# A change to a kernel

A Trainium2 kernel in Tile. Each change is traced through the code before it is run; then its result is given, and at the end why.

## The inputs

From the reference program:

~~~python
D_MODEL = 1024
BATCH = 1
SEQ = 128
DEPTH = 2
DEC_BATCH = 1
DEC_SEQ = 1024
PAST_LEN = 128
GRID_W = 64
HEAD_DIM = 64
N_ATT_HEADS = 4
ATT_WIDTH = N_ATT_HEADS * 2 * HEAD_DIM
N_FOURIER_GROUPS = 4
FOURIER_GROUP_DIM = 64
FOURIER_WIDTH = N_FOURIER_GROUPS * FOURIER_GROUP_DIM
N_GMLP_HEADS = 4
GMLP_HEAD_DIM = 64
GMLP_WIDTH = N_GMLP_HEADS * GMLP_HEAD_DIM
CHUNK = 128
MIX_WIDTH = ATT_WIDTH + FOURIER_WIDTH + GMLP_WIDTH
IN_WIDTH = 4 * ATT_WIDTH + 2 * FOURIER_WIDTH + 3 * GMLP_WIDTH
ROPE_THETA = 10000.0
DEEPNORM_ALPHA = (2.0 * DEPTH) ** 0.25
DEEPNORM_BETA = (8.0 * DEPTH) ** -0.25
LN_EPS = 1e-5
RMS_EPS = 1e-5
BLOCK_Q = 128
kernel_name = 'hybrid_diffattn_fnet_gmlp_flow_step'
_drawn_inputs = setup_inputs
def setup_inputs(seed: int = 0) -> dict:
    key = jax.random.key(seed)
    ks = jax.random.split(key, 20)
    f32 = jnp.float32
    def nrm(k, shape, s):
        return jax.random.normal(k, shape, f32) * s
    return {
        'x_prompt': nrm(ks[0], (BATCH, SEQ, D_MODEL), 1.0),
        'x_sample': nrm(ks[1], (DEC_BATCH, DEC_SEQ, D_MODEL), 1.0),
        'c': nrm(ks[2], (DEC_BATCH, D_MODEL), 1.0),
        'cache_k': nrm(ks[3], (DEC_BATCH, DEPTH, N_ATT_HEADS, PAST_LEN, 2 * HEAD_DIM), 1.0),
        'cache_v': nrm(ks[4], (DEC_BATCH, DEPTH, N_ATT_HEADS, PAST_LEN, 2 * HEAD_DIM), 1.0),
        'c_ctx': nrm(ks[5], (D_MODEL,), 1.0),
        'w_ada': nrm(ks[6], (DEPTH, D_MODEL, 3 * D_MODEL), D_MODEL ** -0.5),
        'b_ada': nrm(ks[7], (DEPTH, 3 * D_MODEL), 0.02),
        'w_in': nrm(ks[8], (DEPTH, D_MODEL, IN_WIDTH), D_MODEL ** -0.5),
        'w_out': nrm(ks[9], (DEPTH, MIX_WIDTH, D_MODEL), DEEPNORM_BETA * MIX_WIDTH ** -0.5),
        'lam_q1': nrm(ks[10], (DEPTH, HEAD_DIM), 0.1),
        'lam_k1': nrm(ks[11], (DEPTH, HEAD_DIM), 0.1),
        'lam_q2': nrm(ks[12], (DEPTH, HEAD_DIM), 0.1),
        'lam_k2': nrm(ks[13], (DEPTH, HEAD_DIM), 0.1),
        'subln_w': 1.0 + nrm(ks[14], (DEPTH, 2 * HEAD_DIM), 0.02),
        'fourier_w': nrm(ks[15], (DEPTH, N_FOURIER_GROUPS, FOURIER_GROUP_DIM, FOURIER_GROUP_DIM), FOURIER_GROUP_DIM ** -0.5),
        'gmlp_ws': nrm(ks[16], (DEPTH, N_GMLP_HEADS, CHUNK, CHUNK), CHUNK ** -0.5),
        'gmlp_bs': nrm(ks[17], (DEPTH, N_GMLP_HEADS, CHUNK), 0.02),
        'ln_g': 1.0 + nrm(ks[18], (DEPTH, D_MODEL), 0.02),
        'ln_b': nrm(ks[19], (DEPTH, D_MODEL), 0.02),
    }
def setup_inputs(seed=0):
    import zlib
    import numpy as np
    out = dict(_drawn_inputs(seed))
    spreads = {}
    factors = {'cache_k': 6.319,
     'cache_v': 5.984,
     'lam_q1': 8.0,
     'lam_k1': 8.0,
     'lam_q2': 5.034,
     'lam_k2': 4.164,
     'subln_w': 8.0,
     'gmlp_bs': 8.0}
    for name, (base, spread) in spreads.items():
        noise = np.random.default_rng([zlib.crc32(name.encode()), seed]).standard_normal(out[name].shape)
        drawn = base * np.exp(spread * noise) if base else spread * noise
        out[name] = __import__('jax').numpy.asarray(drawn.astype(out[name].dtype))
    for name, factor in factors.items():
        out[name] = (out[name] * factor).astype(out[name].dtype)
    return out
~~~

## The kernel

This version passes the check below. Parts that the changes do not touch are left out, as marked.

~~~python
import math
from contextlib import ExitStack
import numpy as np
import concourse.bass as bass
import concourse.tile as tile
from concourse import mybir
from concourse._compat import with_exitstack
F32 = mybir.dt.float32
F32R = mybir.dt.float32r
AF = mybir.ActivationFunctionType
ALU = mybir.AluOpType
AX = mybir.AxisListType
D = 1024
L = 2
H = 4
SEQ_S = 1024
SEQ_P = 128
NT = 9
TOK = 1152
CH = 384
KT = 8
ALPHA = (2.0 * L) ** 0.25
LN_EPS = 1e-5
RMS_EPS = 1e-5
LAM_INIT = [0.8 - 0.6 * math.exp(-0.3 * l) for l in range(L)]
SWAP = [k ^ 16 for k in range(32)]
PACE = 2
SHARE = [1, 1, 1, 1]
EARLY, LATE = 200, 0
MODS_POOL = (1, 5)
MHEAD = 2
MFILL = 500
START_X = (1, 2, 0, 1, 1, 1, 1, 2)
START_W = (0, 0, 1, 2, 0, 0, 0, 0)
H_POOL = ()
AFF = 3
NACT = ()
NEARLY = 6
SPLIT = ()
FILL = [1500, 1500, 1700, 3000]
U_Q, U_K, U_V, U_G, U_F, U_GF, U_U, U_VM, U_GM = 0, 4, 8, 12, 16, 18, 20, 22, 24
X_TAGS = {"wr": ("wraw", "woraw", "wada", "tabr", "mr", "ba"), "z": ("zz", "sh", "gt", "vT", "gmt", "gmg", "fot", "vs", "bd", "pqp", "ws", "kc", "vc", "Pp", "modacc"), "Q": ("Q", "bdr", "wsr", "h32"),
          "sq": ("sq", "wft", "dftp", "msq", "bds", "cb", "cs4")}
X_BUFS = {"wr": 2, "z": 3, "Q": 2, "sq": 3, "X": 2}
X_TAGS = {n: t for t, names in X_TAGS.items() for n in names}
def f(ap):
    return ap.bitcast(F32)
@with_exitstack
def backbone_step(ctx, tc, xs, xp, cT, w_ada, b_ada, w_in, w_out, ckT, cv, lamv, wf, wsT, bsT,
                  ln_g, ln_b, cst, rope, dft, y_s, y_p, new_k, new_v):
    nc = tc.nc
    pe, dve, act, pool, sp = nc.tensor, nc.vector, nc.scalar, nc.gpsimd, nc.sync
    cp = ctx.enter_context(tc.tile_pool(name="cp", bufs=1))
    hp = ctx.enter_context(tc.tile_pool(name="hp", bufs=1))
    wp = ctx.enter_context(tc.tile_pool(name="wp", bufs=3))
    bp = ctx.enter_context(tc.tile_pool(name="bp", bufs=1))
    st = ctx.enter_context(tc.tile_pool(name="st", bufs=4))
    ps = ctx.enter_context(tc.tile_pool(name="ps", bufs=1, space=bass.MemoryType.PSUM))
    dr = ctx.enter_context(tc.tile_pool(name="dr", bufs=1, space=bass.MemoryType.DRAM))
    def psS(shape=(128, 3, 512), name="S"):
        return ps.tile(list(shape), F32, name=name, tag="S", bufs=2)
    def psM(shape=(128, 512), name="mm"):
        return ps.tile(list(shape), F32, name=name, tag="mm", bufs=2)
    def tW(shape, name="w", dt=F32R):
        return wp.tile(list(shape), dt, name=name, tag="W", bufs=3)
    def tX(shape, name="x", dt=F32):
        tag = X_TAGS.get(name, "X")
        return wp.tile(list(shape), dt, name=name, tag=tag, bufs=X_BUFS[tag])
    def tB(tag, shape, name, dt=F32R):
        return bp.tile(list(shape), dt, name=name, tag=tag, bufs=2)
    def tR(shape=(128, TOK), name="r", dt=F32):
        return bp.tile(list(shape), dt, name=name, tag="R", bufs=3)
    def tP(shape=(128, TOK), name="p", dt=F32):
        return bp.tile(list(shape), dt, name=name, tag="P", bufs=3)
    def tA(shape=(128, 2, NT, 256), name="a", dt=F32R):
        return bp.tile(list(shape), dt, name=name, tag="A", bufs=1)
    def small(shape, name, bufs=3, dt=F32):
        return st.tile(list(shape), dt, name=name, tag=name, bufs=bufs)
    cs = cp.tile([128, 256], F32, name="cs")
    sp.dma_start(cs, cst[:, 0:256])
    ident, onesm = cs[:, 0:128], cs[:, 128:256]
    rp = cp.tile([128, 2, SEQ_S], F32, name="rp")
    epsr = cp.tile([128, 1], F32, name="epsr")
    halfn = cp.tile([128, 1], F32, name="halfn")
    dve.memset(epsr, RMS_EPS)
    dve.memset(halfn, -0.5)
    sel2 = cp.tile([128, 2, 2], F32, name="sel2")
    dve.memset(sel2, 0.0)
    for c in range(2):
        dve.memset(sel2[:, c, c:c + 1], 1.0)
    csil = cp.tile([128, KT, 2], F32, name="csil")
    cs4 = tX([128, KT, 4], "cs4", F32R)
    cb = tX([128, 34], "cb")
    modT = [cp.tile([128, 2, KT, 2], F32, name=f"modT{l}") for l in range(L)]
    gate_d = dr.tile([L, 2, D], F32, name="gate_d")
    x1_d = [dr.tile([128, D], F32, name=f"x1_{t}") for t in range(NT)]
    mix_d = [dr.tile([128, NT, 6, 128], F32, name=f"mix_{l}") for l in range(L)]
    neglam = cp.tile([128, L], F32, name="neglam")
    subs = cp.tile([128, L], F32, name="subs")
    def silu_c():
        sp.dma_start(cb, cT)
        c_in = cb[:, 0:16]
        e = tX([128, KT * 2], "gt")
        t = act.activation(e, c_in, AF.Tanh, scale=0.5)
        with tc.issue_after(t.ins):
            act.preload_act_table_set("natural_log_exp_and_others")
        dve.tensor_scalar(e, e, 0.5, 0.5, op0=ALU.mult, op1=ALU.add)
        c2 = csil.rearrange("p k c -> p (k c)")
        dve.tensor_tensor(c2, c_in, e, op=ALU.mult)
        dve.tensor_copy(cs4[:, :, 0:2], csil)
        dve.tensor_tensor(cs4[:, :, 2:4], csil, f(cs4[:, :, 0:2]), op=ALU.subtract)
    def small_consts():
        lt = tB("K", [128, 512], "lamt", F32)
        sp.dma_start(lt, lamv.partition_broadcast(128))
        pr = tB("V", [128, 256], "lamp", F32)
        dve.tensor_tensor(pr, lt[:, 0:256], lt[:, 256:512], op=ALU.mult)
        s = tX([128, 4], "gt")
        dve.tensor_reduce(s, pr.rearrange("p (a d) -> p a d", a=4), axis=AX.X, op=ALU.add)
        act.activation(s, s, AF.Exp)
        for l in range(L):
            dve.scalar_tensor_tensor(neglam[:, l:l + 1], s[:, L + l:L + l + 1], -LAM_INIT[l], s[:, l:l + 1],
                                     op0=ALU.add, op1=ALU.subtract)
            dve.tensor_scalar(subs[:, l:l + 1], cb[:, 32 + l:33 + l], -0.5 * (1.0 - LAM_INIT[l]), None, op0=ALU.mult)
    def mods_bias(l, part):
        ba = tX([2, D], "ba")
        sp.dma_start(ba, b_ada[l, part * D:(part + 1) * D].partition_broadcast(2))
        return ba
    def mods_finish(l, part, acc, ba):
        for n in range(2):
            dve.tensor_tensor(ba[:, n * 512:(n + 1) * 512], acc[n], ba[:, n * 512:(n + 1) * 512], op=ALU.add)
        if part == 2:
            sp.dma_start(gate_d[l], ba)
            return
        pt = psM((128, KT, 2), "modt")
        for kt in range(KT):
            pe.transpose(pt[:, kt, :], ba[:, kt * 128:(kt + 1) * 128], ident[0:2, 0:2])
        if part == 1:
            dve.tensor_scalar(modT[l][:, 1], pt, 1.0, None, op0=ALU.add)
        else:
            dve.tensor_copy(modT[l][:, 0], pt)
    def mods(l, part):
        acc = [tX([128, D], "macc") for _ in range(2)]
        for kt in range(KT):
# ... lines 144 to 157 left out
        for n in range(2):
            for c in range(2):
                pe.matmul(mres[:, n], lhsT=sel2[:, c], rhs=acc[c][:, n * 512:(n + 1) * 512], start=c == 0, stop=c == 1)
        mods_finish(l, part, [mres[:, n] for n in range(2)], ba)
        yield 1000
    def norm_stats(src):
        bs = small([128, 2, 6], "bns")
        for i in range(2):
            dve.bn_stats(bs[:, i], src[:, i * 512:(i + 1) * 512])
        mv = small([128, 2], "mv")
        dve.bn_aggr(mv, bs)
        rs = small([128, 2], "rs")
        dve.tensor_scalar(rs[:, 0:1], mv[:, 1:2], LN_EPS, None, op0=ALU.add)
        pool.tensor_tensor(rs[:, 1:2], rs[:, 0:1], halfn, op=ALU.pow)
        return mv[:, 0:1], rs[:, 1:2]
    def normalize(dst, src, on_act=False):
        mu, rstd = norm_stats(src)
        if on_act:
            nb = small([128, 1], "nb")
            dve.scalar_tensor_tensor(nb, mu, -1.0, rstd, op0=ALU.mult, op1=ALU.mult)
            act.activation(dst, src, AF.Identity, bias=nb, scale=rstd)
        else:
            dve.tensor_scalar(dst, src, mu, rstd, op0=ALU.subtract, op1=ALU.mult)
    def load_x0(t):
        if t in (5, 6, 8):
            xn = tX((128, D), "x0") if t == 5 else tB("K" if t == 6 else "V", (128, D), "x0", F32)
        else:
            xn = (tR if t % 2 else tP)((128, D), "x0")
        sp.dma_start(xn, xp if t == 8 else xs[t * 128:(t + 1) * 128])
        return xn
    Hc = {}
    def new_h():
        for c in range(3):
            Hc[c] = hp.tile([128, 2, KT, CH], F32R, name=f"H{c}", tag=f"H{c}", bufs=1)
    def make_h(l, t, xn):
        cnd = 1 if t == 8 else 0
        c, o = t // 3, (t % 3) * 128
        for half in range(2):
            ks = slice(half * 4, half * 4 + 4)
            h32 = tX([128, 4, 128], "h32")
            pt = psS((128, 4, 128), "xt")
            for j in range(4):
                kt = half * 4 + j
                pe.transpose(pt[:, j, :], xn[:, kt * 128:(kt + 1) * 128], ident)
            for j in range(4):
                kt = half * 4 + j
                sc, sh = modT[l][:, 1, kt, cnd:cnd + 1], modT[l][:, 0, kt, cnd:cnd + 1]
                if half == 0 or l:
                    act.activation(h32[:, j], pt[:, j], AF.Identity, bias=sh, scale=sc)
                else:
                    dve.tensor_scalar(h32[:, j], pt[:, j], sc, sh, op0=ALU.mult, op1=ALU.add)
            hi, lo = Hc[c][:, 0, ks, o:o + 128], Hc[c][:, 1, ks, o:o + 128]
            act.activation(hi, h32, AF.Copy)
            pool.tensor_tensor(lo, h32, f(hi), op=ALU.subtract)
    def make_h_pair(l, c, kp, xs3):
        h32 = tX([128, 2, CH], "h32")
        if c == 1 and kp % 2 == 0:
            pts = [psM((128, CH), "xt") for _ in range(2)]
        else:
            pt = psS((128, 2, 512), "xt")
            pts = [pt[:, 0, :CH], pt[:, 1, :CH]]
        for j in range(2):
            kt = 2 * kp + j
            pt = pts[j]
            for i, xn in enumerate(xs3):
                pe.transpose(pt[:, i * 128:(i + 1) * 128], xn[:, kt * 128:(kt + 1) * 128], ident)
            for cnd, sl in ((0, slice(0, 256 if c == 2 else CH)), (1, slice(256, CH))):
                if cnd == 0 or c == 2:
                    sc, sh = modT[l][:, 1, kt, cnd:cnd + 1], modT[l][:, 0, kt, cnd:cnd + 1]
                    if j and c >= AFF:
                        dve.tensor_scalar(h32[:, j, sl], pt[:, sl], sc, sh, op0=ALU.mult, op1=ALU.add)
                    else:
                        act.activation(h32[:, j, sl], pt[:, sl], AF.Identity, bias=sh, scale=sc)
        ks = slice(2 * kp, 2 * kp + 2)
        hi, lo = Hc[c][:, 0, ks], Hc[c][:, 1, ks]
        act.activation(hi, h32, AF.Copy)
        (pool if c * 4 + kp in H_POOL else dve).tensor_tensor(lo, h32, f(hi), op=ALU.subtract)
    def start(proj):
        raw = [hp.tile([128, 3, KT, 256], F32, name="wa", tag=f"H{c}", bufs=1) for c in (1, 2)]
        raw.append(tA((128, 2, KT, 256), "wa", F32))
        raw = [r[:, i] for r in raw for i in range(r.shape[1])]
        xn = []
        Hc[0] = hp.tile([128, 2, KT, CH], F32R, name="H0", tag="H0", bufs=1)
        z = psS(name="z")
        def project(q):
            for kt in (2 * q, 2 * q + 1):
                for i in range(3):
                    for n, (a, b) in enumerate(((0, 0), (0, 1), (1, 0))):
                        pe.matmul(z[:, i, :CH], lhsT=proj.w[i][:, a, kt, :], rhs=Hc[0][:, b, kt, :],
                                  start=kt == 0 and n == 0, stop=kt == KT - 1 and n == 2)
        for q in range(4):
            cols = slice(q * 256, q * 256 + 256)
            for part in (1, 0):
# ... lines 251 to 258 left out
                        normalize(xn[-1], xn[-1], on_act=len(xn) in NACT)
                for _ in range(START_W[b]):
                    proj.load_to(proj.loaded, "wraw2" if proj.loaded else "wraw")
                n = 4 if b in SPLIT else 2
                acc = psM((n, 256), "macc")
                if b in SPLIT:
                    for hf in range(2):
                        hl = tB("KV"[hf], (128, 2, 4, 256), "was")
                        split(hl[:, 0], hl[:, 1], w[:, 4 * hf:4 * hf + 4], dve)
                        for e, m in ((0, 4), (1, 2)):
                            for k in range(4):
                                kt = 4 * hf + k
                                pe.matmul(acc[0:m], lhsT=cs4[:, kt, 0:m], rhs=hl[:, e, k],
                                          start=kt == e == 0, stop=e == 1 and kt == KT - 1)
                else:
                    for kt in range(KT):
                        pe.matmul(acc, lhsT=csil[:, kt, :], rhs=w[:, kt], start=kt == 0, stop=kt == KT - 1)
                sb = tX([n, 256], "modacc")
                act.activation(sb, acc, AF.Copy)
                pt = psM((128, 2, n), "modt")
                for j in range(2):
                    pe.transpose(pt[:, j], sb[:, j * 128:(j + 1) * 128], ident[0:n, 0:n])
                m = modT[0][:, part, 2 * q:2 * q + 2]
                bias = cb[:, 16 + part * KT + 2 * q:18 + part * KT + 2 * q].unsqueeze(2).to_broadcast([128, 2, 2])
                dve.scalar_tensor_tensor(m, pt[:, :, 0:2], float(part), bias, op0=ALU.add, op1=ALU.add)
                if n == 4:
                    dve.tensor_tensor(m, m, pt[:, :, 2:4], op=ALU.add)
            make_h_pair(0, 0, q, xn[:3])
            if q:
                project(q - 1)
                proj.units[q - 1].begin()
        project(3)
        sp.dma_start(rp, rope)
        for c in (1, 2):
            Hc[c] = hp.tile([128, 2, KT, CH], F32R, name=f"H{c}", tag=f"H{c}", bufs=1)
        late = []
        for i in range(NEARLY, 6):
            normalize(xn[i], xn[i], on_act=i + 1 in NACT)
# ... lines 297 to 303 left out
        for _ in proj.gen(range(0, 3), together=True, chunks=(1,)):
# ... lines 305 to 307 left out
        for kp in range(4):
            make_h_pair(0, 2, kp, xn[6:9])
    def load_unit(l, u, hi, lo, eng=pool, name="wraw"):
        raw = tX([128, KT, 128], name)
        sp.dma_start(raw, w_in[l, u].rearrange("p (k m) -> p k m", k=KT))
        act.activation(hi, raw, AF.Copy)
        eng.tensor_tensor(lo, raw, f(hi), op=ALU.subtract)
    def load_w128(l, u, name="wraw"):
        w = tW([128, 2, KT, 128], "w128")
        load_unit(l, u, w[:, 0], w[:, 1], name=name)
        return w
    def load_w256(l, u):
        whi, wlo = tW([128, KT, 256], "whi"), tW([128, KT, 256], "wlo")
        for j in range(2):
            load_unit(l, u + j, whi[:, :, j * 128:(j + 1) * 128], wlo[:, :, j * 128:(j + 1) * 128], dve if j else pool)
        return whi, wlo
    def mm_dims(w, c, late=None):
        z = psM((128, CH), "z")
        n = 0
        for kt in range(KT):
            for a, b in ((0, 0), (0, 1), (1, 0)):
                pe.matmul(z, lhsT=w[:, a, kt, :], rhs=Hc[c][:, b, kt, :], start=n == 0, stop=n == 23)
                n += 1
            if kt == 3 and late:
                late()
            yield 486
        return z
# ... lines 335 to 351 left out
    def silu_to(dst, z, tmp):
        act.activation(tmp, z, AF.Exp, scale=-1.0)
        act.activation(tmp, tmp, AF.Ln, bias=1.0)
        act.activation(tmp, tmp, AF.Exp, scale=-1.0)
        dve.tensor_tensor(dst, z, tmp, op=ALU.mult)
    def rotate(z, c, scale, dst, prompt):
# ... lines 358 to 369 left out
        return dst
    def split_k(K, sl, src):
        for m, a, b in ((0, 0, 64), (1, 64, 0)):
            act.activation(K[a:a + 64, m, sl], src[a:a + 64], AF.Copy)
            pool.tensor_tensor(K[b:b + 64, m, sl], src[a:a + 64], f(K[a:a + 64, m, sl]), op=ALU.subtract)
    res = {}
    class KUnit:
        def __init__(self, l, h):
            self.u = (l, U_K + h)
            self.l, self.h = l, h
        def begin(self):
            K = self.K = tB("K", [128, 2, TOK], "K")
            kp = self.kp = small([128, 128], "kp", 2)
            kc = tX([128, 128], "kc")
            sp.dma_start(kc, ckT[self.l, self.h])
            split_k(K, slice(SEQ_S, TOK), kc)
            res["k", self.l, self.h] = K, kp
        def chunk(self, c, z):
            r = rotate(z, c, 1.0, None, self.kp)
            split_k(self.K, slice(c * CH, c * CH + r.shape[1]), r)
            if c == 2:
                sp.dma_start(new_k[self.l, self.h], self.kp)
    class QUnit:
        def __init__(self, l, h):
            self.u = (l, U_Q + h)
            self.key = ("q", l, h)
        def begin(self):
            self.r, self.p = tR(name="qr"), small([128, 128], "qp", 2)
            res[self.key] = self.r, self.p
        def chunk(self, c, z):
            rotate(z, c, 0.125, self.r, self.p)
    class VUnit:
        def __init__(self, l, h):
            self.u = (l, U_V + h)
            self.l, self.h = l, h
        def begin(self):
            V = self.V = tB("V", [128, 2, NT, 128], "V")
            self.vp = small([128, 128], "vp", 2)
            vc = tX([128, 128], "vc")
            sp.dma_start(vc, cv[self.l, self.h])
            act.activation(V[:, 0, 8], vc, AF.Copy)
            pool.tensor_tensor(V[:, 1, 8], vc, f(V[:, 0, 8]), op=ALU.subtract)
            res["v", self.l, self.h] = V, self.vp
        def chunk(self, c, z):
            vT = tX([128, CH], "vT")
            act.activation(vT, z, AF.Copy)
            return lambda: self.turn(c, vT)
        def turn(self, c, vT):
            V = self.V
# ... lines 419 to 429 left out
        def __init__(self, l, u, key):
            self.u = (l, u)
            self.key = key
        def begin(self):
            self.gs = res[self.key] = tR(name="gs")
        def chunk(self, c, z):
            silu_to(self.gs[:, c * CH:(c + 1) * CH], z, tX([128, CH], "gt"))
    finished = set()
    class Units:
        def __init__(self, units):
            self.units, self.w, self.loaded = units, {}, 0
        def load_to(self, i, name="wraw"):
            while self.loaded <= min(i, len(self.units) - 1):
                self.w[self.loaded] = load_w128(*self.units[self.loaded].u, name)
                self.loaded += 1
        def gen(self, which, together=False, chunks=(0, 1, 2)):
            late = None
            for g in ([which] if together else [[i] for i in which]):
                self.load_to(g[-1])
                if chunks[0] == 0:
                    for i in g:
                        self.units[i].begin()
                for c in chunks:
                    for i in g:
                        z = yield from mm_dims(self.w[i], c, late)
                        with tc.high_priority(offset=LATE):
                            late = self.units[i].chunk(c, z)
                        if c == chunks[0] and i == g[0]:
                            self.load_to(g[-1] + 1)
                        yield 0
                for i in g if chunks[-1] == 2 else ():
                    del self.w[i]
                    finished.add(self.units[i].u)
            if late:
                late()
    class Stream:
        def __init__(self, *gens):
            self.gens, self.debt = list(gens), 0.0
        def fill(self, ns):
            self.debt += ns
            while self.gens and self.debt > 0:
                try:
                    self.debt -= next(self.gens[0])
                except StopIteration:
                    self.gens.pop(0)
            if not self.gens:
                self.debt = 0.0
        def until(self, *units):
            while self.gens and not finished.issuperset(units):
                self.debt = 0.0
                self.fill(1)
        def drain(self):
            self.fill(float("inf"))
            self.debt = 0.0
    def softmax_diff(l, p1, p2, zz, name):
        rz = small([128, 2], "rz")
        dve.reciprocal(rz, zz)
        pool.tensor_scalar(p2, p2, rz[:, 1:2], neglam[:, l:l + 1], op0=ALU.mult, op1=ALU.mult)
        return dve.scalar_tensor_tensor(p1, p1, rz[:, 0:1], p2, op0=ALU.mult, op1=ALU.add)
    def square_o(o, n):
        sq = tX([128, 256], "sq")
        act.activation(sq[:, :n], o, AF.Square)
        return sq
    def finish_o(l, o, ms, sq, n, gs, sl):
        pe.matmul(ms, lhsT=onesm, rhs=sq[:, :n], start=True, stop=True)
        dve.scalar_tensor_tensor(gs[:, sl], o, subs[:, l:l + 1], gs[:, sl], op0=ALU.mult, op1=ALU.mult)
        m = tX([128, 256], "msq")[:, :n]
        act.activation(m, ms, AF.Identity, bias=epsr)
# ... lines 498 to 503 left out
    class Head:
        def __init__(self, l, h):
            self.l, self.h = l, h
            (self.K, self.kp), (self.qr, self.qp) = (res.pop((n, l, h)) for n in "kq")
        def begin_values(self):
            (self.V, self.vp), self.gs = (res.pop((n, self.l, self.h)) for n in "vg")
        def pack(self, p):
            qr, qs = self.qr, slice(p * 256, p * 256 + 256)
            Q = self.Q = tX([128, 3, 256], "Q", F32R)
# ... lines 513 to 519 left out
        def score(self, Q, i, m, zz):
            S, K = psS(), self.K
# ... lines 522 to 531 left out
            P = tP(name="P")
# ... lines 533 to 535 left out
        def transpose(self, i, a):
            if i % 2 == 0:
                self.A = tA()
            T = psS((128, 3, 4, 128), "T")
            ql = slice((i % 2) * 128, (i % 2) * 128 + 128)
            for kt in range(NT):
                pe.transpose(T[:, kt // 3, kt % 3, :], a[:, kt * 128:(kt + 1) * 128], ident)
            hi = self.A[:, 0, :, ql].rearrange("p (c k) q -> p c k q", c=3)
            lo = self.A[:, 1, :, ql].rearrange("p (c k) q -> p c k q", c=3)
            act.activation(hi, T[:, :, 0:3], AF.Copy)
            dve.tensor_tensor(lo, T[:, :, 0:3], f(hi), op=ALU.subtract)
        def values(self, p):
            pv = psS((128, 2, 256), "pv")
            for kt in range(NT):
                for e, (a, b) in enumerate(((0, 0), (0, 1), (1, 0))):
                    pe.matmul(pv[:, 0, :], lhsT=self.V[:, a, kt, :], rhs=self.A[:, b, kt, :],
                              start=kt == 0 and e == 0, stop=kt == 8 and e == 2)
            sq = square_o(pv[:, 0], 256)
            return lambda: finish_o(self.l, pv[:, 0], pv[:, 1], sq, 256, self.gs, slice(p * 256, (p + 1) * 256))
        def store(self):
            sp.dma_start(mix_d[self.l][:, :, self.h, :], self.gs.rearrange("p (t k) -> p t k", t=NT))
        def prompt(self):
# ... lines 558 to 560 left out
            P = tX([128, 2, 128], "Pp")
            for m in range(2):
                S = psM((128, 128), "sp")
# ... lines 564 to 580 left out
    def attention(l, fill):
# ... lines 582 to 585 left out
        for n in range(8 * H + 2):
            h, i = min(n // 8, H - 1), n % 8
            if n < 8 * H:
# ... lines 589 to 592 left out
                if i % 2 == 0:
                    Q = Qn
# ... lines 595 to 639 left out
    TG = [[0, 1], [2, 3], [4, 5], [6, 7], [8]]
# ... lines 641 to 674 left out
    def local_f(l):
        ff = [tX((128, 4, 256), "ff") for _ in range(2)]
        fp = small([128, 1, 256], "fp", 1)
        res["f", l] = ff, fp
        w = load_w256(l, U_F)
        for ts in TG:
            z = yield from mm_tok(w, ts)
            t = ts[0] % 4
            act.activation(fp if ts[0] == 8 else ff[ts[0] // 4][:, t:t + 2], z, AF.Copy)
    def local_gmlp(l):
        ug, vm = (res.pop((n, l)) for n in ("u", "vm"))
        bs = small([128, H], "bs", 1)
        sp.dma_start(bs, bsT[l])
        vr = tA((128, 2, NT, 256), "vr")
        for j in range(2):
            cj = slice(j * 128, (j + 1) * 128)
            ws = tX([128, 2, 128], "ws")
            sp.dma_start(ws, wsT[l, :, 2 * j:2 * j + 2])
            wsr = tX([128, 2, 2, 128], "wsr", F32R)
            split(wsr[:, 0], wsr[:, 1], ws)
            split(vr[:, 0, :, cj], vr[:, 1, :, cj], vm[:, :, cj], dve if j else pool)
            mg = tP((128, NT, 128), "mg")
            for hh in range(2):
                h = 2 * j + hh
                ch = slice(h * 64, (h + 1) * 64)
                for t0, t1 in ((0, 5), (5, 9)):
                    s = psS((128, t1 - t0, 64), "sg")
                    for n, (a, b) in enumerate(((0, 0), (0, 1), (1, 0))):
                        pe.matmul(s, lhsT=wsr[:, a, hh, :], rhs=vr[:, b, t0:t1, ch], start=n == 0, stop=n == 2)
                    dve.scalar_tensor_tensor(mg[:, t0:t1, hh * 64:(hh + 1) * 64], s, bs[:, h:h + 1],
                                             ug[:, t0:t1, ch], op0=ALU.add, op1=ALU.mult)
                    yield 400
            mt = tP((128, NT, 128), "mt")
            pt = psS((128, 3, 4, 128), "mtt")
            for t in range(NT):
                pe.transpose(pt[:, t // 3, t % 3], mg[:, t], ident)
            act.activation(mt.rearrange("p (a t) k -> p a t k", a=3), pt[:, :, 0:3], AF.Copy)
            sp.dma_start(mix_d[l][:, :, 4 + j, :], mt)
            yield 1000
    def split(hi, lo, src, eng=None):
        act.activation(hi, src, AF.Copy)
        (eng or pool).tensor_tensor(lo, src, f(hi), op=ALU.subtract)
    def fourier_weights(l, j):
        wt = tX([128, 64], "wft")
        sp.dma_start(wt, wf[l, j])
        bd = tX([128, 2, 128], "bd")
        pool.memset(bd, 0.0)
        pw = psS((128, 2, 64), "pw")
        bds = tX([128, 2, 128], "bds")
        sp.dma_start(bds, cst[:, 256:512].rearrange("p (q k) -> p q k", q=2))
        for q in range(2):
            pe.matmul(pw[:, q], lhsT=bds[:, q], rhs=wt, start=True, stop=True)
        for g in range(2):
            r = slice(64 * g, 64 * g + 64)
            dve.tensor_copy(bd[r, :, 64 * g:64 * g + 64], pw[r])
        bdr = tX([128, 2, 2, 128], "bdr", F32R)
        split(bdr[:, 0], bdr[:, 1], bd)
        return bdr
    def fourier_tables(l, eo, tab):
        for hf in range(2):
            raw = tX((128, 2, 512), "tabr")
            sp.dma_start(raw, dft[eo, hf].rearrange("p (a n) -> p a n", a=2))
            sl = slice(2 * hf, 2 * hf + 2)
            split(tab[0][:, sl], tab[1][:, sl], raw, dve if hf else pool)
    PASSES = ((0, 0), (0, 1), (1, 0))
    def local_fourier(l):
        gsf = [res.pop(("gf", l, j)) for j in range(2)]
        ff, fp = res.pop(("f", l))
        tab = {1: (tB("K", [128, 4, 512], "tabk"), tB("V", [128, 4, 512], "tabv"))}
        fourier_tables(l, 1, tab[1])
        yield 0
        bdr, fo = [], []
        for j in range(2):
            cj = slice(j * 128, (j + 1) * 128)
            w = tW((128, 4, 4, 128), "fo")
            fo.append(w)
            for eo, op in ((1, ALU.subtract), (0, ALU.add)):
                t = tX((128, 4, 128), "fot")
                dve.tensor_tensor(t, ff[0][:, :, cj], ff[1][:, :, cj], op=op)
                split(w[:, 2 * eo], w[:, 2 * eo + 1], t)
            yield 0
        ta = tA((128, 2, 4, 512), "taba")
        tab[0] = ta[:, 0], ta[:, 1]
        fourier_tables(l, 0, tab[0])
        dftp = tX((128, 256), "dftp")
        sp.dma_start(dftp, cst[:, 512:768])
        for j in range(2):
            cj = slice(j * 128, (j + 1) * 128)
            bdr = fourier_weights(l, j)
            w = fo[j]
            PQ = tW((128, 2, 2, 2, 256), "PQ")
            F = res["F", l, j] = tR(name="F")
            sp_ = psS((128, 256), "dftp")
            pe.matmul(sp_, lhsT=fp[:, 0, cj], rhs=dftp, start=True, stop=True)
            pq = tX((128, 2, 256), "pqp", F32R)
# ... lines 770 to 784 left out
            for b in range(2):
                dve.tensor_copy(e512[:, b], f(PQ[:, b, 1, 0, 0:1]).to_broadcast([128, 2]))
                dve.memset(f(PQ[:, b, 1, 0, 0:1]), 0.0)
            uv = psS((128, 3, 512), "uv")
            for n, (a, b) in enumerate(PASSES):
                pe.matmul(uv[:, 2, 128:130], lhsT=bdr[:, a, 0], rhs=e512[:, b], start=n == 0, stop=n == 2)
            for q in range(2):
                for n, (a, b) in enumerate(PASSES):
                    pe.matmul(uv[:, q], lhsT=bdr[:, a, q], rhs=PQ[:, b, q], start=n == 0, stop=n == 2)
            n = 0
            for q in range(2):
                for a, b in PASSES:
                    pe.matmul(uv[:, 2, 0:128], lhsT=bdr[:, a, q], rhs=pq[:, b, q * 128:(q + 1) * 128],
                              start=n == 0, stop=n == 5)
                    n += 1
            yield 2500
            U = uv[:, 0].rearrange("p (e k) -> p e k", e=2)
            vs = tX((128, 2, 256), "vs")
            act.activation(vs, uv[:, 1].rearrange("p (e k) -> p e k", e=2), AF.Copy)
            act.activation(F[:, 512:513], uv[:, 2, 128:129], AF.Copy)
            act.activation(F[:, SEQ_S:], uv[:, 2, 0:128], AF.Copy)
            dve.tensor_tensor(F[:, 0:512].rearrange("p (k e) -> p e k", e=2), U, vs, op=ALU.add)
            dve.tensor_tensor(F[:, 1022:513:-2], U[:, 0, 1:], vs[:, 0, 1:], op=ALU.subtract)
            dve.tensor_tensor(F[:, 1023:512:-2], U[:, 1], vs[:, 1], op=ALU.subtract)
            (pool if j == 0 else dve).tensor_tensor(F, F, gsf[j], op=ALU.mult)
    def load_w_out(l):
        wo = {}
        def load(kt, hi, lo):
            raw = tX((128, D), "woraw")
            sp.dma_start(raw, w_out[l, kt * 128:(kt + 1) * 128, :])
            split(hi, lo, raw, dve if kt % 2 else pool)
            wo[kt] = hi, lo
        for kt, tg in ((0, "V"), (1, "K")):
            t = tB(tg, [128, 2, D], "wob")
            load(kt, t[:, 0], t[:, 1])
            yield 0
        yield "proj"
        h2 = hp.tile([128, 6, D], F32R, name="wo2", tag="H2", bufs=1)
        for i, kt in enumerate((2, 3, 6)):
            load(kt, h2[:, 2 * i], h2[:, 2 * i + 1])
            yield 0
        yield "fourier"
        t = tB("V", [128, 2, D], "wob")
        load(7, t[:, 0], t[:, 1])
        ta = tA((128, 4, D), "woa")
        for i, kt in enumerate((4, 5)):
            load(kt, ta[:, 2 * i], ta[:, 2 * i + 1])
        return wo
    MIX = (0, 1, 2, 3, 6, 7, 4, 5)
    def out_proj(l, wo):
        gate = tR((128, D), "gate")
        ln = tB("K", [128, 2, D], "ln", F32)
        lng, lnb = ln[:, 0], ln[:, 1]
        sp.dma_start(gate, gate_d[l, 0:1, :].partition_broadcast(128))
        sp.dma_start(lng, ln_g[l:l + 1].partition_broadcast(128))
        sp.dma_start(lnb, ln_b[l:l + 1].partition_broadcast(128))
        F = [res.pop(("F", l, j)) for j in range(2)]
        if l + 1 < L:
            new_h()
        for t in (0, 1, 2, 3, 4, 5, 8, 6, 7):
            mr = tX((128, 6, 128), "mr")
            sp.dma_start(mr, mix_d[l][:, t])
            x = tP((128, D), "xr")
            sp.dma_start(x, x1_d[t] if l else (xp if t == 8 else xs[t * 128:(t + 1) * 128]))
            mx = tW((128, 2, KT, 128), "mx")
            split(mx[:, 0, 0:6], mx[:, 1, 0:6], mr, dve if t == 8 else pool)
            for j in range(2):
                split(mx[:, 0, 6 + j], mx[:, 1, 6 + j], F[j][:, t * 128:(t + 1) * 128])
            r = tX((128, D), "rr")
            for n in range(2):
                z = psM((128, 512), "y")
                ns = slice(n * 512, (n + 1) * 512)
                i = 0
                for k, kt in enumerate(MIX):
                    for a, b in PASSES:
                        pe.matmul(z, lhsT=mx[:, a, k, :], rhs=wo[kt][b][:, ns], start=i == 0, stop=i == 23)
                        i += 1
                dve.tensor_tensor(r[:, ns], z, gate[:, ns], op=ALU.mult)
                dve.scalar_tensor_tensor(r[:, ns], x[:, ns], ALPHA, r[:, ns], op0=ALU.mult, op1=ALU.add)
            if t in (5, 8):
                c = 1 if t == 5 else 0
                sp.dma_start(gate, gate_d[l, c:c + 1, :].partition_broadcast(128))
            normalize(r, r, on_act=True)
            pool.tensor_tensor(r, r, lng, op=ALU.mult)
            dve.tensor_tensor(r, r, lnb, op=ALU.add)
            if l + 1 < L:
                sp.dma_start(x1_d[t], r)
                normalize(x, r, on_act=True)
                make_h(l + 1, t, x)
            else:
                sp.dma_start(y_p if t == 8 else y_s[t * 128:(t + 1) * 128], r)
    def projection(l):
        units = []
        for h in range(H):
            units += [KUnit(l, h), VUnit(l, h), QUnit(l, h), GUnit(l, U_G + h, ("g", l, h))]
        return Units(units)
    silu_c()
    proj = projection(0)
    start(proj)
    for l in range(L):
# ... lines 885 to 890 left out
        with tc.manual_schedule(engines={mybir.EngineType.PE}):
            for n, (h, step) in enumerate(attention(l, fill)):
                fill.fill(FILL[h] * SHARE[step])
                if h >= MHEAD:
                    extra.fill(MFILL)
        extra.drain()
        fill.drain()
        wo = load_w_out(l)
        post = Stream(local_gmlp(l))
        fill.gens.append(Units([GUnit(l, U_GF + j, ("gf", l, j)) for j in range(2)]).gen(range(2)))
        fill.fill(1000)
        four = None
        while fill.gens:
            post.fill(700)
            fill.fill(1500)
        post.drain()
        four = Stream(local_fourier(l))
        four.drain()
        try:
            while True:
                next(wo)
        except StopIteration as e:
            wo = e.value
        out_proj(l, wo)
def _constants():
    g = np.arange
    cst = np.zeros((128, 768), np.float32)
    cst[:, 0:128] = np.eye(128)
    cst[:, 128:256] = 1.0 / 128
    a = 2 * np.pi * (np.outer(g(64), g(64)) % 64) / 64
    for i in range(2):
        s = slice(64 * i, 64 * i + 64)
        cst[s, 256 + 64 * i:320 + 64 * i] = np.cos(a)
        cst[s, 384 + 64 * i:448 + 64 * i] = -np.sin(a)
    a = 2 * np.pi * (np.outer(g(128), g(128)) % 128) / 128
    cst[:, 512:640] = np.cos(a) / math.sqrt(128 * 64)
    cst[:, 640:768] = np.sin(a) / math.sqrt(128 * 64)
    inv = (np.float32(10000.0) ** (-g(16, dtype=np.float32) / np.float32(16))).astype(np.float32)
    tok = g(SEQ_S)
    rope = np.zeros((128, 2, SEQ_S), np.float32)
    for p in range(128):
        ax, half, fr = (p % 64) // 32, (p % 32) // 16, p % 16
        pos = (tok // 64 if ax == 0 else tok % 64).astype(np.float32)
        ang = (pos * inv[fr]).astype(np.float32).astype(np.float64)
        rope[p, 0] = np.cos(ang)
        rope[p, 1] = np.sin(ang) * (1 if half else -1)
    l = g(512)[:, None]
    dft = np.zeros((2, 512, 512), np.float64)
    for eo in range(2):
        k = (2 * g(256) + eo)[None, :]
        a = 2 * np.pi * ((l * k) % 1024) / 1024
        dft[eo, :, :256] = np.cos(a) / 256
        dft[eo, :, 256:] = np.sin(a) / 256
    dft[0, :, 256] = np.where(g(512) % 2, -1.0, 1.0) / 256
    dft = dft.astype(np.float32)
    d = dft.reshape(2, 2, 2, 128, 512).transpose(0, 1, 3, 2, 4).reshape(2, 2, 128, 1024)
    return cst, rope, d
def kernel(**inputs):
# ... lines 949 to 976 left out
    args = [nc.dram_tensor(k, v.shape, mybir.dt.from_np(v.dtype), kind="ExternalInput").ap()
            for k, v in arrays.items()]
    args += [nc.dram_tensor(f"out_{k}_dram", s, F32, kind="ExternalOutput").ap() for k, s in outs.items()]
# ... lines 980 to 985 left out
~~~

## The check

Each version is built for the chip and then run in the instruction-level simulator with its race detector on. The run must end, and the outputs must be finite and agree with the reference within bounds. A version can fail by a data race, a semaphore race, a deadlock, NaN or inf, wrong values, a read of memory that it has not written, or a refusal by the build. The simulator fills memory that was never written with NaN and refuses most reads of bytes that still belong to an earlier tile. Tile gives a tile its slot at its first write; tiles of one tag take their slots in the order in which the code first writes them, while other ready work may be reordered; a deadlock over slots is found when the kernel is built. The race detector takes semaphore waits and drains, with what follows from them, as order. Queue order serves between TensorE's matmuls and transposes, except in the row-tile case below; on another engine it does not order a compute instruction's write after an earlier compute instruction's read, whatever the distance. It also counts as data races, when nothing orders them, two engines on one PSUM bank and 32-partition quadrant, reads included; two matmuls from different row tiles of one tiling mode into one bank and quadrant; and two Pool instructions in which different Q7 cores both read or both write the same 16 partitions, the cores being counted from each operand's start partition. A wait on an engine's compute instruction covers its earlier compute instructions. Most reads of SBUF or PSUM bytes last written under another tensor's name are refused, padding included.

## Change 1, to the kernel above

~~~diff
--- before.py
+++ after.py
@@ -30,17 +30,17 @@
 MODS_POOL = (1, 5)
 MHEAD = 2
 MFILL = 500
+TAIL = 4
 START_X = (1, 2, 0, 1, 1, 1, 1, 2)
 START_W = (0, 0, 1, 2, 0, 0, 0, 0)
 H_POOL = ()
 AFF = 3
 NACT = ()
 NEARLY = 6
-SPLIT = ()
 FILL = [1500, 1500, 1700, 3000]
 U_Q, U_K, U_V, U_G, U_F, U_GF, U_U, U_VM, U_GM = 0, 4, 8, 12, 16, 18, 20, 22, 24
 X_TAGS = {"wr": ("wraw", "woraw", "wada", "tabr", "mr", "ba"), "z": ("zz", "sh", "gt", "vT", "gmt", "gmg", "fot", "vs", "bd", "pqp", "ws", "kc", "vc", "Pp", "modacc"), "Q": ("Q", "bdr", "wsr", "h32"),
-          "sq": ("sq", "wft", "dftp", "msq", "bds", "cb", "cs4")}
+          "sq": ("sq", "wft", "dftp", "msq", "bds", "cb")}
 X_BUFS = {"wr": 2, "z": 3, "Q": 2, "sq": 3, "X": 2}
 X_TAGS = {n: t for t, names in X_TAGS.items() for n in names}
 def f(ap):
@@ -89,7 +89,6 @@
     for c in range(2):
         dve.memset(sel2[:, c, c:c + 1], 1.0)
     csil = cp.tile([128, KT, 2], F32, name="csil")
-    cs4 = tX([128, KT, 4], "cs4", F32R)
     cb = tX([128, 34], "cb")
     modT = [cp.tile([128, 2, KT, 2], F32, name=f"modT{l}") for l in range(L)]
     gate_d = dr.tile([L, 2, D], F32, name="gate_d")
@@ -107,8 +106,6 @@
         dve.tensor_scalar(e, e, 0.5, 0.5, op0=ALU.mult, op1=ALU.add)
         c2 = csil.rearrange("p k c -> p (k c)")
         dve.tensor_tensor(c2, c_in, e, op=ALU.mult)
-        dve.tensor_copy(cs4[:, :, 0:2], csil)
-        dve.tensor_tensor(cs4[:, :, 2:4], csil, f(cs4[:, :, 0:2]), op=ALU.subtract)
     def small_consts():
         lt = tB("K", [128, 512], "lamt", F32)
         sp.dma_start(lt, lamv.partition_broadcast(128))
@@ -160,10 +157,10 @@
                 pe.matmul(mres[:, n], lhsT=sel2[:, c], rhs=acc[c][:, n * 512:(n + 1) * 512], start=c == 0, stop=c == 1)
         mods_finish(l, part, [mres[:, n] for n in range(2)], ba)
         yield 1000
-    def norm_stats(src):
-        bs = small([128, 2, 6], "bns")
-        for i in range(2):
-            dve.bn_stats(bs[:, i], src[:, i * 512:(i + 1) * 512])
+    def norm_stats(src, parts=2):
+        bs = small([128, 4, 6], "bns", 2)[:, :parts]
+        for i in range(parts):
+            dve.bn_stats(bs[:, i], src[:, i * D // parts:(i + 1) * D // parts])
         mv = small([128, 2], "mv")
         dve.bn_aggr(mv, bs)
         rs = small([128, 2], "rs")
@@ -186,9 +183,8 @@
         sp.dma_start(xn, xp if t == 8 else xs[t * 128:(t + 1) * 128])
         return xn
     Hc = {}
-    def new_h():
-        for c in range(3):
-            Hc[c] = hp.tile([128, 2, KT, CH], F32R, name=f"H{c}", tag=f"H{c}", bufs=1)
+    def new_h(c):
+        Hc[c] = hp.tile([128, 2, KT, CH], F32R, name=f"H{c}", tag=f"H{c}", bufs=1)
     def make_h(l, t, xn):
         cnd = 1 if t == 8 else 0
         c, o = t // 3, (t % 3) * 128
@@ -237,7 +233,7 @@
         raw.append(tA((128, 2, KT, 256), "wa", F32))
         raw = [r[:, i] for r in raw for i in range(r.shape[1])]
         xn = []
-        Hc[0] = hp.tile([128, 2, KT, CH], F32R, name="H0", tag="H0", bufs=1)
+        new_h(0)
         z = psS(name="z")
         def project(q):
             for kt in (2 * q, 2 * q + 1):
@@ -259,30 +255,17 @@
                         normalize(xn[-1], xn[-1], on_act=len(xn) in NACT)
                 for _ in range(START_W[b]):
                     proj.load_to(proj.loaded, "wraw2" if proj.loaded else "wraw")
-                n = 4 if b in SPLIT else 2
-                acc = psM((n, 256), "macc")
-                if b in SPLIT:
-                    for hf in range(2):
-                        hl = tB("KV"[hf], (128, 2, 4, 256), "was")
-                        split(hl[:, 0], hl[:, 1], w[:, 4 * hf:4 * hf + 4], dve)
-                        for e, m in ((0, 4), (1, 2)):
-                            for k in range(4):
-                                kt = 4 * hf + k
-                                pe.matmul(acc[0:m], lhsT=cs4[:, kt, 0:m], rhs=hl[:, e, k],
-                                          start=kt == e == 0, stop=e == 1 and kt == KT - 1)
-                else:
-                    for kt in range(KT):
-                        pe.matmul(acc, lhsT=csil[:, kt, :], rhs=w[:, kt], start=kt == 0, stop=kt == KT - 1)
-                sb = tX([n, 256], "modacc")
+                acc = psM((2, 256), "macc")
+                for kt in range(KT):
+                    pe.matmul(acc, lhsT=csil[:, kt, :], rhs=w[:, kt], start=kt == 0, stop=kt == KT - 1)
+                sb = tX([2, 256], "modacc")
                 act.activation(sb, acc, AF.Copy)
-                pt = psM((128, 2, n), "modt")
+                pt = psM((128, 2, 2), "modt")
                 for j in range(2):
-                    pe.transpose(pt[:, j], sb[:, j * 128:(j + 1) * 128], ident[0:n, 0:n])
-                m = modT[0][:, part, 2 * q:2 * q + 2]
+                    pe.transpose(pt[:, j], sb[:, j * 128:(j + 1) * 128], ident[0:2, 0:2])
                 bias = cb[:, 16 + part * KT + 2 * q:18 + part * KT + 2 * q].unsqueeze(2).to_broadcast([128, 2, 2])
-                dve.scalar_tensor_tensor(m, pt[:, :, 0:2], float(part), bias, op0=ALU.add, op1=ALU.add)
-                if n == 4:
-                    dve.tensor_tensor(m, m, pt[:, :, 2:4], op=ALU.add)
+                dve.scalar_tensor_tensor(modT[0][:, part, 2 * q:2 * q + 2], pt, float(part), bias,
+                                         op0=ALU.add, op1=ALU.add)
             make_h_pair(0, 0, q, xn[:3])
             if q:
                 project(q - 1)
@@ -290,7 +273,7 @@
         project(3)
         sp.dma_start(rp, rope)
         for c in (1, 2):
-            Hc[c] = hp.tile([128, 2, KT, CH], F32R, name=f"H{c}", tag=f"H{c}", bufs=1)
+            new_h(c)
         late = []
         for i in range(NEARLY, 6):
             normalize(xn[i], xn[i], on_act=i + 1 in NACT)
@@ -737,13 +720,12 @@
             sl = slice(2 * hf, 2 * hf + 2)
             split(tab[0][:, sl], tab[1][:, sl], raw, dve if hf else pool)
     PASSES = ((0, 0), (0, 1), (1, 0))
-    def local_fourier(l):
-        gsf = [res.pop(("gf", l, j)) for j in range(2)]
+    def fourier_prepare(l):
         ff, fp = res.pop(("f", l))
         tab = {1: (tB("K", [128, 4, 512], "tabk"), tB("V", [128, 4, 512], "tabv"))}
         fourier_tables(l, 1, tab[1])
         yield 0
-        bdr, fo = [], []
+        fo, bdr = [], []
         for j in range(2):
             cj = slice(j * 128, (j + 1) * 128)
             w = tW((128, 4, 4, 128), "fo")
@@ -751,17 +733,24 @@
             for eo, op in ((1, ALU.subtract), (0, ALU.add)):
                 t = tX((128, 4, 128), "fot")
                 dve.tensor_tensor(t, ff[0][:, :, cj], ff[1][:, :, cj], op=op)
-                split(w[:, 2 * eo], w[:, 2 * eo + 1], t)
+                split(w[:, 2 * eo], w[:, 2 * eo + 1], t, pool if eo else dve)
+            yield 0
+        for j in range(2):
+            bdr.append(fourier_weights(l, j))
             yield 0
         ta = tA((128, 2, 4, 512), "taba")
         tab[0] = ta[:, 0], ta[:, 1]
         fourier_tables(l, 0, tab[0])
+        res["four", l] = fo, bdr, tab, fp
+        yield 0
+    def local_fourier(l):
+        gsf = [res.pop(("gf", l, j)) for j in range(2)]
+        fo, bdr, tab, fp = res.pop(("four", l))
         dftp = tX((128, 256), "dftp")
         sp.dma_start(dftp, cst[:, 512:768])
         for j in range(2):
             cj = slice(j * 128, (j + 1) * 128)
-            bdr = fourier_weights(l, j)
-            w = fo[j]
+            w, bd = fo[j], bdr[j]
             PQ = tW((128, 2, 2, 2, 256), "PQ")
             F = res["F", l, j] = tR(name="F")
             sp_ = psS((128, 256), "dftp")
@@ -786,17 +775,17 @@
                 dve.tensor_copy(e512[:, b], f(PQ[:, b, 1, 0, 0:1]).to_broadcast([128, 2]))
                 dve.memset(f(PQ[:, b, 1, 0, 0:1]), 0.0)
             uv = psS((128, 3, 512), "uv")
-            for n, (a, b) in enumerate(PASSES):
-                pe.matmul(uv[:, 2, 128:130], lhsT=bdr[:, a, 0], rhs=e512[:, b], start=n == 0, stop=n == 2)
-            for q in range(2):
-                for n, (a, b) in enumerate(PASSES):
-                    pe.matmul(uv[:, q], lhsT=bdr[:, a, q], rhs=PQ[:, b, q], start=n == 0, stop=n == 2)
             n = 0
             for q in range(2):
                 for a, b in PASSES:
-                    pe.matmul(uv[:, 2, 0:128], lhsT=bdr[:, a, q], rhs=pq[:, b, q * 128:(q + 1) * 128],
+                    pe.matmul(uv[:, 2, 0:128], lhsT=bd[:, a, q], rhs=pq[:, b, q * 128:(q + 1) * 128],
                               start=n == 0, stop=n == 5)
                     n += 1
+            for n, (a, b) in enumerate(PASSES):
+                pe.matmul(uv[:, 2, 128:130], lhsT=bd[:, a, 0], rhs=e512[:, b], start=n == 0, stop=n == 2)
+            for q in range(2):
+                for n, (a, b) in enumerate(PASSES):
+                    pe.matmul(uv[:, q], lhsT=bd[:, a, q], rhs=PQ[:, b, q], start=n == 0, stop=n == 2)
             yield 2500
             U = uv[:, 0].rearrange("p (e k) -> p e k", e=2)
             vs = tX((128, 2, 256), "vs")
@@ -806,32 +795,32 @@
             dve.tensor_tensor(F[:, 0:512].rearrange("p (k e) -> p e k", e=2), U, vs, op=ALU.add)
             dve.tensor_tensor(F[:, 1022:513:-2], U[:, 0, 1:], vs[:, 0, 1:], op=ALU.subtract)
             dve.tensor_tensor(F[:, 1023:512:-2], U[:, 1], vs[:, 1], op=ALU.subtract)
-            (pool if j == 0 else dve).tensor_tensor(F, F, gsf[j], op=ALU.mult)
+            dve.tensor_tensor(F, F, gsf[j], op=ALU.mult)
     def load_w_out(l):
         wo = {}
         def load(kt, hi, lo):
             raw = tX((128, D), "woraw")
             sp.dma_start(raw, w_out[l, kt * 128:(kt + 1) * 128, :])
-            split(hi, lo, raw, dve if kt % 2 else pool)
+            split(hi, lo, raw, dve if kt in (1, 2, 3) else pool)
             wo[kt] = hi, lo
-        for kt, tg in ((0, "V"), (1, "K")):
+        for kt, tg in ((0, "V"), (1, "K"), (7, "V")):
             t = tB(tg, [128, 2, D], "wob")
             load(kt, t[:, 0], t[:, 1])
-            yield 0
-        yield "proj"
         h2 = hp.tile([128, 6, D], F32R, name="wo2", tag="H2", bufs=1)
         for i, kt in enumerate((2, 3, 6)):
             load(kt, h2[:, 2 * i], h2[:, 2 * i + 1])
-            yield 0
-        yield "fourier"
-        t = tB("V", [128, 2, D], "wob")
-        load(7, t[:, 0], t[:, 1])
         ta = tA((128, 4, D), "woa")
         for i, kt in enumerate((4, 5)):
             load(kt, ta[:, 2 * i], ta[:, 2 * i + 1])
         return wo
     MIX = (0, 1, 2, 3, 6, 7, 4, 5)
-    def out_proj(l, wo):
+    def load_mix(l, t, first=False):
+        mr = tX((128, 6, 128), "mr0" if first else "mr")
+        sp.dma_start(mr, mix_d[l][:, t])
+        mx = hp.tile([128, 2, KT, 128], F32R, name="mx0", tag="H1", bufs=1) if first else tW((128, 2, KT, 128), "mx")
+        split(mx[:, 0, 0:6], mx[:, 1, 0:6], mr, dve if t == 8 else pool)
+        return mx
+    def out_proj(l, wo, mx):
         gate = tR((128, D), "gate")
         ln = tB("K", [128, 2, D], "ln", F32)
         lng, lnb = ln[:, 0], ln[:, 1]
@@ -839,21 +828,20 @@
         sp.dma_start(lng, ln_g[l:l + 1].partition_broadcast(128))
         sp.dma_start(lnb, ln_b[l:l + 1].partition_broadcast(128))
         F = [res.pop(("F", l, j)) for j in range(2)]
-        if l + 1 < L:
-            new_h()
         for t in (0, 1, 2, 3, 4, 5, 8, 6, 7):
-            mr = tX((128, 6, 128), "mr")
-            sp.dma_start(mr, mix_d[l][:, t])
+            if t:
+                mx = load_mix(l, t)
             x = tP((128, D), "xr")
             sp.dma_start(x, x1_d[t] if l else (xp if t == 8 else xs[t * 128:(t + 1) * 128]))
-            mx = tW((128, 2, KT, 128), "mx")
-            split(mx[:, 0, 0:6], mx[:, 1, 0:6], mr, dve if t == 8 else pool)
             for j in range(2):
-                split(mx[:, 0, 6 + j], mx[:, 1, 6 + j], F[j][:, t * 128:(t + 1) * 128])
+                split(mx[:, 0, 6 + j], mx[:, 1, 6 + j], F[j][:, t * 128:(t + 1) * 128], pool if t else dve)
             r = tX((128, D), "rr")
-            for n in range(2):
-                z = psM((128, 512), "y")
-                ns = slice(n * 512, (n + 1) * 512)
+            last = l + 1 == L and t == 7
+            nc_ = TAIL if last else 2
+            w = D // nc_
+            for n in range(nc_):
+                z = psM((128, w), "y")
+                ns = slice(n * w, (n + 1) * w)
                 i = 0
                 for k, kt in enumerate(MIX):
                     for a, b in PASSES:
@@ -864,12 +852,22 @@
             if t in (5, 8):
                 c = 1 if t == 5 else 0
                 sp.dma_start(gate, gate_d[l, c:c + 1, :].partition_broadcast(128))
+            if last:
+                mu, rstd = norm_stats(r, nc_)
+                for ns in (slice(0, 512), slice(512, D)):
+                    dve.scalar_tensor_tensor(r[:, ns], r[:, ns], mu, lng[:, ns], op0=ALU.subtract, op1=ALU.mult)
+                for ns in (slice(0, 512), slice(512, D)):
+                    dve.scalar_tensor_tensor(r[:, ns], r[:, ns], rstd, lnb[:, ns], op0=ALU.mult, op1=ALU.add)
+                    sp.dma_start(y_s[t * 128:(t + 1) * 128, ns], r[:, ns])
+                continue
             normalize(r, r, on_act=True)
             pool.tensor_tensor(r, r, lng, op=ALU.mult)
             dve.tensor_tensor(r, r, lnb, op=ALU.add)
             if l + 1 < L:
                 sp.dma_start(x1_d[t], r)
                 normalize(x, r, on_act=True)
+                if t // 3 not in Hc:
+                    new_h(t // 3)
                 make_h(l + 1, t, x)
             else:
                 sp.dma_start(y_p if t == 8 else y_s[t * 128:(t + 1) * 128], r)
@@ -895,23 +893,16 @@
                     extra.fill(MFILL)
         extra.drain()
         fill.drain()
-        wo = load_w_out(l)
-        post = Stream(local_gmlp(l))
+        post = Stream(local_gmlp(l), fourier_prepare(l))
         fill.gens.append(Units([GUnit(l, U_GF + j, ("gf", l, j)) for j in range(2)]).gen(range(2)))
         fill.fill(1000)
-        four = None
         while fill.gens:
             post.fill(700)
             fill.fill(1500)
         post.drain()
-        four = Stream(local_fourier(l))
-        four.drain()
-        try:
-            while True:
-                next(wo)
-        except StopIteration as e:
-            wo = e.value
-        out_proj(l, wo)
+        Hc.clear()
+        Stream(local_fourier(l)).drain()
+        out_proj(l, load_w_out(l), load_mix(l, 0, first=True))
 def _constants():
     g = np.arange
     cst = np.zeros((128, 768), np.float32)
~~~

### Trace

1. The hunks, in order.
   - Constants: `TAIL = 4` is added; `SPLIT` and the `cs4` tag entry are dropped.
   - `cs4` loses its tile (tag "sq") and its two writes in `silu_c`.
   - `norm_stats` takes `parts`; "bns" becomes `[128, 4, 6]` with 2 buffers and is sliced.
   - `new_h(c)` makes one H tile; `start` uses it and loses the `SPLIT` branch.
   - `local_fourier` is cut in two. `fourier_prepare` (tags K, V, W, z, sq, Q, A, wr, S) runs in `post`, beside the gate units. In the rest, two matmul groups in `uv[:, 2]` trade places, and the product with `gsf` moves to DVE.
   - `load_w_out` becomes a plain function; kt 7 loads third.
   - `load_mix` is new: for t=0 it uses "mr0" and an `hp` tile of tag H1.
   - `out_proj` gets a four-part last tile.
   - The layer loop clears `Hc` and reorders its calls.

2. Removed names. The printed uses of `cs4` and `SPLIT` all go with their definitions, as do the waits of the two `cs4` writes. `modT[0]` still comes from `pt` of shape (128,2,2) plus `bias`, the former n=2 path. Lines 251 to 258 and 885 to 890 are left out, so an unseen use of a dropped name cannot be judged.

3. Statistics. With `parts=2` the slices are 0:512 and 512:1024; with 4 they are 0:256, 256:512, 512:768, 768:1024. `bn_stats` writes `bs[:, 0..parts-1]`, and `bn_aggr` reads the slice `[:, :parts]`, so rows 2 and 3 are not read when unwritten. Equal counts make the aggregate the same mean and variance. "bns" goes from 3×48 to 2×96 bytes, 48 more before padding. Each pair is consumed by its own `bn_aggr` before another is needed; two buffers cannot block.

4. How does `fourier_prepare` interleave with the gate units? `fill.fill(1000)` takes 3 yields of 486. Each loop trip gives `post` 700, then `fill` 1500. `local_gmlp` yields 4×400+1000 per j, 5200 in all. Seven trips give 4900 and consume all 5200 (the tenth yield starts from 4200), so trip 8 (5600) finds gmlp ended and starts `fourier_prepare`. It yields 0 every time, so it runs whole in that call. By then `fill` has been given 1000+7×1500=11500, which is 24 yields (23.66 rounded up). That is three chunks of eight: gate unit 0 has issued every matmul of chunk 2, and its `silu_to` has not been issued.

5. Can the W slots (3) lock? First writes come in the order w128 of unit 0, w128 of unit 1 (loaded by `self.load_to(g[-1] + 1)` after the first chunk), fo0, fo1, PQ0, PQ1. fo0 takes the third slot. fo1 needs unit 0's weights freed; their last readers are the matmuls counted in step 4, already issued and independent of fo1. PQ0 takes unit 1's slot after that unit's matmuls. PQ1 takes fo0's, read only at j=0. No wait points back at a later first write.

6. The z tag (3) is tighter. Its order is four "fot", bd0, bd1, then "gt" for unit 0 chunk 2. The last two fot tiles stay until fo1 is split, hence until unit 0's matmuls end. bd0 takes the third slot and frees when `split(bdr[:, 0], bdr[:, 1], bd)` is done; bd1 and gt follow. Does any of those need that gt? The PSUM `z` of chunk 2 waits for it, but bd needs only `pw` (tag S), wft and bds (sq), and Q. The gate unit uses tag mm, not S. The chain ends.

7. Q has 2 slots: wsr0, wsr1, bdr0, bdr1. The wsr tiles end with gmlp's matmuls, issued earlier, and both bdr tiles live until `local_fourier` reads `bdr[j]`. h32 follows only in `make_h`. On A (1 slot) the order is vr, taba, woa, each read out by already issued work before the next write. On wr, each tabr frees after its split.

8. Data of the split generator. `res["f", l]` must exist when `fourier_prepare` starts. Its producer `local_f` must have been queued in the left-out lines 885 to 890; `extra.drain()` and `fill.drain()` still come first. `res["four", l]` is set before the last yield, and `post.drain()` precedes `local_fourier`. `gsf` is popped after `while fill.gens` empties, so both gate tiles are complete in issue. The interior lines 770 to 784 are left out.

9. PSUM order in `uv[:, 2]`. The six-pass group on columns 0:128 now ends before the e512 group on 128:130 starts. The Trainium skill's PSUM page says a `first_mm` clears a bank's written bits, not its data. The first group has no further matmul, so its sum stands. `uv[:, 0]` and `uv[:, 1]` are other banks.

10. K and V. tabk and tabv hold one slot each. wob kt 0 takes V's other slot, kt 1 K's other; kt 7 takes tabv's after the Fourier matmuls, and `ln` takes tabk's. All those readers are issued before `load_w_out(l)` is called. No yield is left in that function, so it returns the dictionary with keys 0 to 7.

11. H tags. `mx0` in H1 is 2×8×128×4=8192 bytes against 24576 for an H tile. Its slot comes free when layer l's reads of H1 end, and the gate units have ended by `Hc.clear()`. Indices 0:6 are written by `load_mix`, 6 and 7 by the `F` splits in `out_proj`, before the t=0 matmuls. Hc[1] is first written at t=3, after those readers in code. Hc[0] starts at t=0.

12. H2: `wo2` is read until t=7, yet `new_h(2)` is called at t=8, before t=6 and 7. Does the first write of Hc[2] starve t=6 and 7? It waits; t=8's two h32 tiles fill Q. Tile t=6 then transposes into two S slots and frees its x. Tile t=7's projection needs psM, W, wr, P and X slots, none held by h32 or `pt`. Its matmuls end, wo2 frees, and the h32 copies proceed. A block, not a cycle.

13. "mr0" is absent from `X_TAGS`, so it lands in "X" (2 slots): 3072 bytes against 4096 for rr. The ff tiles in X were read out by the "fot" subtractions and additions. The DRAM rows it reads come from head and gmlp stores issued earlier, as tile accesses that Tile orders.

14. Last tile, l=1 and t=7: four `z` of 256 columns, one bank each, rotate through two mm slots. r becomes (r−mu)·lng, then times rstd plus lnb: the same function as normalize, scale, add. Both halves reach `y_s[896:1024, ns]`. `gate` was switched back to row 0 at t=8. The scalar operands mu and rstd are [128,1] SBUF columns, legal on VectorE.

15. Engine choice. `split` with `dve` takes two SBUF inputs starting at partition 0, so the two-quadrant hang of the VectorE page has no trigger. Nothing goes from Pool to PSUM.

16. Weighing. No fault was followed to an end. The riskiest new access is fo1's first write amid the gate units with fot and bd queued behind it; the 24 yields that issue all of unit 0's matmuls first close it. A pass is forecast, with the left-out lines the main doubt.

Verdict before the run: it passes the check (chance of passing: 87 in 100).

### Result

The version passed the check.

## Why change 1 passed

A near version deadlocked:

~~~text
DeadlockException: Deadlock detected!
Tile xr_6566 (needed by I-6567, InstDMACopy from kernel.py::836) is waiting for a slot of tag 'P' of pool 'bp' (bufs=3); all of that tag's slots are held by xr_6220, xr_6336, xr_6451.
Tile woraw_6081 (needed by I-6082, InstDMACopy from kernel.py::803) is waiting for a slot of tag 'wr' of pool 'wp' (bufs=2); all of that tag's slots are held by woraw_6067, woraw_6074.
Tile wo2_6066 (needed by I-6069, InstActivation from kernel.py::699) is waiting for a slot of tag 'H2' of pool 'hp' (bufs=1); all of that tag's slots are held by H2_479.
[cut]
~~~

From that version to this one (the hunks that bear on the fault; 6 others are left out):

~~~diff
--- before.py
+++ after.py
@@ -857,5 +867,5 @@
                 sp.dma_start(x1_d[t], r)
                 normalize(x, r, on_act=True)
-                if t % 3 == 0:
+                if t // 3 not in Hc:
                     new_h(t // 3)
                 make_h(l + 1, t, x)
@@ -892,13 +901,7 @@
             fill.fill(1500)
         post.drain()
-        four = local_fourier(l)
-        for n, _ in enumerate(four):
-            if n == MIX_AT:
-                mx = load_mix(l, 0, first=True)
-            if n in W_AT:
-                wo.update(next(w_out_parts))
-        for w in w_out_parts:
-            wo.update(w)
-        out_proj(l, wo, mx)
+        Hc.clear()
+        Stream(local_fourier(l)).drain()
+        out_proj(l, load_w_out(l), load_mix(l, 0, first=True))
 def _constants():
     g = np.arange
~~~

The weakest place is tag H2, which has one slot shared by the H tile `Hc[2]` and `wo2`. `out_proj` visits tiles as 0, 1, 2, 3, 4, 5, 8, 6, 7, so tile 8 reaches chunk 2 first.

The near version had `if t % 3 == 0:` and no clearing. At t=8 it made no tile, so `make_h` would write the old `Hc[2]`. That old tile could not be released before this write. The write needs tile 8's projection, which reads kt 2, 3 and 6 from `wo2`, and `wo2` needs the old tile's slot. The message fits: `wo2_6066` waits while `H2_479` holds H2. `woraw_6081` waits behind two raw tiles (likely those for kt 2 and 3), and `xr_6566` waits behind three x tiles (likely t=0 to 2).

Here `Hc.clear()` and `if t // 3 not in Hc:` give t=8 a new tile, which t=6 and t=7 also use. The old tile ends with the layer's projections. The new tile waits for `wo2`'s last matmuls at t=7, and those need nothing from it.

The deciding rule is in the message and the check's slot rule: a first write waits while another tile holds the slot. Release after all accessors is Tile's behaviour.

On a chip. No chip run of this version is shown, and a pass in the simulator leaves that open.

The trace in hindsight. Step 12 decided it: it places `new_h(2)` at t=8 and follows t=6 and t=7 until `wo2` frees, "A block, not a cycle". It took the new tile as given and never asked what an old `Hc[2]` would do. `Hc.clear()` appears only as an item of step 1 and a point in time in step 11. Step 16 ranked fo1's first write as riskiest; the near run points at H2.

The 24 yields, 5200, 8192 bytes and the slot orders recount correctly.

Steps 2, 8 and 16 leaned on or noted left-out lines. The pass settles, for the simulator, that no dropped name is still needed and that `res["f", l]` exists in time.

To carry over. When a one-slot tag alternates between a cached tile and a scratch tile and the visit order is not ascending, check that the first visitor of each group gets a new tile; a late write to the old one keeps its slot held and can close a cycle.
